# A change to a kernel

A Trainium2 kernel in raw Bass. Each change is traced through the code before it is run; then its result is given, and at the end why.

## The inputs

From the reference program:

~~~python
D_MODEL = 1024
BATCH = 1
SEQ = 512
DEPTH = 2
MEM_LEN = 256
D_FF = ((8 * D_MODEL // 3 + 255) // 256) * 256
D_MIX = D_MODEL
W_A = 3 * D_MIX // 8
W_B = 3 * D_MIX // 8
W_C = D_MIX - W_A - W_B
RG_BLOCK = 64
RG_HEADS = W_A // RG_BLOCK
RG_CONV_K = 4
RG_C = 8.0
GLA_HEADS = 4
GLA_DV = W_B // GLA_HEADS
GLA_DK = GLA_DV // 2
GLA_RANK = 16
GLA_TAU = 16.0
GLA_CHUNK = 64
CONV_K = 31
CONV_GROUPS = 4
XA_HEADS = 4
XA_HEAD_DIM = D_MODEL // XA_HEADS
ALPHA = (2.0 * DEPTH) ** 0.25
BETA = (8.0 * DEPTH) ** -0.25
EPS = 1e-5
SPLIT_SIZES = (W_A, W_A, GLA_HEADS * GLA_DK, GLA_HEADS * GLA_DK, W_B, W_B, GLA_RANK, 2 * W_C)
N_IN_COLS = 2 * W_A + 2 * GLA_HEADS * GLA_DK + 2 * W_B + GLA_RANK + 2 * W_C
kernel_name = "hybrid_rglru_gla_conformer_deepnorm"
~~~

The reference program's inputs, by name, type and shape:

~~~text
x: float32 [1, 512, 1024]
mem: float32 [1, 256, 1024]
ffn1_w_in: float32 [2, 1024, 5632]
ffn1_w_out: float32 [2, 2816, 1024]
ln1_g: float32 [2, 1024]
ln1_b: float32 [2, 1024]
mix_w_in: float32 [2, 1024, 2448]
rg_conv_w: float32 [2, 4, 384]
rg_conv_b: float32 [2, 384]
rg_w_r: float32 [2, 6, 64, 64]
rg_b_r: float32 [2, 384]
rg_w_i: float32 [2, 6, 64, 64]
rg_b_i: float32 [2, 384]
rg_lambda: float32 [2, 384]
gla_w_gate: float32 [2, 16, 192]
gla_b_gate: float32 [2, 192]
gla_norm_g: float32 [2, 96]
cv_dw_w: float32 [2, 31, 256]
cv_dw_b: float32 [2, 256]
cv_gn_g: float32 [2, 256]
cv_gn_b: float32 [2, 256]
mix_w_out: float32 [2, 1024, 1024]
ln2_g: float32 [2, 1024]
ln2_b: float32 [2, 1024]
xa_w_q: float32 [2, 1024, 1024]
xa_w_kv: float32 [2, 1024, 2048]
xa_w_o: float32 [2, 1024, 1024]
ln3_g: float32 [2, 1024]
ln3_b: float32 [2, 1024]
ffn2_w_in: float32 [2, 1024, 5632]
ffn2_w_out: float32 [2, 2816, 1024]
ln4_g: float32 [2, 1024]
ln4_b: float32 [2, 1024]
~~~

## The kernel

This version passes the check below. Parts that the changes do not touch are left out, as marked.

~~~python
import concourse.bass as bass
from concourse import mybir
from contextlib import ExitStack
F32 = mybir.dt.float32
F32R = mybir.dt.float32r
U32 = mybir.dt.uint32
ALU = mybir.AluOpType
ACT = mybir.ActivationFunctionType
AX = mybir.AxisListType
LAYERS = 2
SEQ = 512
D = 1024
MEM = 256
D_FF = 2816
P = 128
KT = D // P
FT = D_FF // P
TT = SEQ // P
ALPHA = (2.0 * LAYERS) ** 0.25
EPS = 1e-5
W_A, W_B, W_C = 384, 384, 256
AT, CT = W_A // P, W_C // P
RG_K, CONV_K = 4, 31
HEADS, DK, DV, RANK, CHUNK = 4, 48, 96, 16, 64
NCHUNK = SEQ // CHUNK
LR_ROW = DV
DVT = 3
MIXK = AT + HEADS + CT
# ... lines 29 to 47 stand in the diff
    return (layer * SLOTS + s) % SPLIT
HALF = SEQ // 2
HALVES = (slice(0, HALF), slice(HALF, SEQ))
BY_HALVES = (True, False, True, True)
# ... lines 52 to 63 left out
def x_count(layer, n, k, h=0):
# ... lines 65 to 81 left out
NC_ = 897
MIX_STEPS = [("xa", 0, 0, None), ("xa", 1, 1, None), ("xa", 2, 0, ("xa", 0)),
             ("cg", 0, 1, ("xa", 1)), ("ca", 0, 2, None), ("k", 0, 0, ("xa", 2)),
             ("k", 1, 1, ("cg", 0)), ("q", 0, 0, ("k", 0)), ("q", 1, 1, ("k", 1)),
# ... lines 86 to 98 stand in the diff
        return 3
    return HEADS if s - S_MIX in [MIX_SLOT["g", j] for j in range(DVT)] else 1
def raw_count(n):
    return 16 * sum(pieces(i % SLOTS) for i in range(n % RAW, n + 1, RAW))
# ... lines 103 to 106 left out
EV = {e: n + 1 for n, e in enumerate(EVAC)}
MIX_ORDER = [("r", 0), ("r", 1), ("r", 2), ("h", 0), ("h", 1), ("h", 2), ("h", 3),
             ("c", 0), ("c", 1)]
MIXED = [("r", 0), ("r", 1), ("r", 2), ("h", 0), ("h", 1), ("h", 2), ("c", 0), ("c", 1)]
# ... lines 111 to 113 left out
U_SPACE = 1088
SHIFT = U_SPACE + KT * MEM - 6 * SEQ
U_BANK = (6, 7, 4, 5)
def hybrid_decoder(nc, x_in, mem_in, consts_in, vecs_in, mats_in, w_in1, w_out1, w_in2, w_out2,
                   w_mix, w_v, w_mixout, w_kv, w_q, w_o, out):
    ctx = ExitStack()
    with ctx:
        def sb(name, shape, dt=F32):
            return ctx.enter_context(nc.sbuf_tensor(name, shape, dt))
        def sem(name):
            return ctx.enter_context(nc.semaphore(name))
        x = sb("x", [P, KT, SEQ])
        act_hi = sb("act_hi", [P, KT, SEQ], F32R)
        act_lo = sb("act_lo", [P, KT, SEQ], F32R)
        raw = sb("raw", [P, RAW, UNITS * P])
        w_hi = sb("w_hi", [P, SPLIT, UNITS * P], F32R)
        w_lo = sb("w_lo", [P, SPLIT, UNITS * P], F32R)
# ... lines 131 to 140 left out
        with ExitStack() as part:
            h_hi = part.enter_context(nc.sbuf_tensor("h_hi", [P, FT, SEQ], F32R))
            h_lo = part.enter_context(nc.sbuf_tensor("h_lo", [P, FT, SEQ], F32R))
        with ExitStack() as part:
            tmp = part.enter_context(nc.sbuf_tensor("tmp", [P, 2 * FT * SEQ], F32))
        def overlay(name, at, shape):
            with ExitStack() as part:
                part.enter_context(nc.sbuf_tensor("before_" + name, [P, at], F32))
                return part.enter_context(nc.sbuf_tensor(name, shape, F32R))
# ... lines 150 to 159 left out
        region_end = ctx.enter_context(nc.sbuf_tensor("region", [P, 2 * FT * SEQ], F32))
        psum = ctx.enter_context(nc.psum_tensor("psum", [P, 8, SEQ], F32))
# ... lines 162 to 166 left out
        def bank(b, rows=P, cols=SEQ):
            return psum[0:rows, b, 0:cols]
# ... lines 169 to 188 left out
        mem_raw = tmp[:, U_SPACE:U_SPACE + KT * MEM].rearrange("p (k m) -> p k m", k=KT)
# ... lines 190 to 217 left out
        def mixed_tile(k):
            kind, i = MIXED[k]
            return {"r": XC, "c": CC, "h": OO}[kind][i]
        consts_loaded = sem("consts_loaded")
        x_loaded = [sem(f"x_loaded{part}") for part in range(4)]
        vectors_loaded, mem_loaded = sem("vectors_loaded"), sem("mem_loaded")
        raw_loaded = [sem(f"raw_loaded{j}") for j in range(RAW)]
        w_hi_made = sem("w_hi_made")
        slot_split = sem("slot_split")
        slot_multiplied = sem("slot_multiplied")
# ... lines 228 to 230 left out
        gate_silu = sem("gate_silu")
        h_made = sem("h_made")
        h_split = sem("h_split")
# ... lines 234 to 239 left out
        half_done = sem("half_done")
# ... lines 241 to 249 left out
        rg_scanned = sem("rg_scanned")
# ... lines 251 to 282 left out
        def _(sp):
            def begin(layer, s):
                n = layer * SLOTS + s
                if n >= RAW:
                    sp.wait_ge(slot_split, n - RAW + 1)
                return raw[:, n % RAW, 0:slot_width(s)], raw_loaded[n % RAW]
            def rows(dram, n):
                return dram[bass.ds(n, 1)].rearrange("a p n -> (a p) n")
            def by_tile(t):
                return t.rearrange("p (k c) -> p k c", c=P)
            def load(dram, layer, s, i, per_layer):
                to, loaded = begin(layer, s)
                sp.dma_start(to, rows(dram, layer * per_layer + i)).then_inc(loaded, 16)
# ... lines 296 to 301 stand in the diff
                to, loaded = begin(layer, s)
                to, key, low = by_tile(to), by_tile(mix_tile(layer, "k", 0)), by_tile(
                    mix_tile(layer, "g", 0))
                sp.dma_start(to[:, :, 0:DK], key[:, :, 0:DK]).then_inc(loaded, 16)
                sp.dma_start(to[:, :, CHUNK:P], key[:, :, CHUNK:P]).then_inc(loaded, 16)
                sp.dma_start(to[:, :, DK:CHUNK],
                             low[:, :, LR_ROW:LR_ROW + RANK]).then_inc(loaded, 16)
            def head_gates(layer, s, j):
                to, loaded = begin(layer, s)
                for h in range(HEADS):
                    sp.dma_start(by_tile(to)[:, :, h * 32:(h + 1) * 32],
                                 by_tile(mix_tile(layer, "g", h))[:, :, j * 32:(j + 1) * 32]
                                 ).then_inc(loaded, 16)
            def mixed_weights(layer, s, m):
                to, loaded = begin(layer, s)
                src = rows(w_mixout, layer * KT + m)
                sp.dma_start(to[:, 0:AT * P], src[:, 0:AT * P]).then_inc(loaded, 16)
                for h in range(HEADS):
                    sp.dma_start(by_tile(to[h * 32:(h + 1) * 32, AT * P:(AT + DVT) * P]),
                                 src[0:DV, (AT + h) * P:(AT + h + 1) * P].rearrange(
                                     "(j i) c -> i j c", j=DVT)).then_inc(loaded, 16)
                sp.dma_start(to[:, (AT + DVT) * P:MIXT * P],
# ... lines 324 to 338 stand in the diff
                        head_gates(layer, S_MIX + s, i)
                    else:
                        load(w_mix, layer, S_MIX + s, MIX_AT[kind, i], len(MIX_TILES))
                stage(w_kv, layer, S_K, 8, 16)
                for m in range(KT):
                    mixed_weights(layer, S_MIXOUT + m, m)
                stage(w_kv, layer, S_V, 8, 16, 8)
# ... lines 346 to 352 stand in the diff
                    sp.dma_start(out[:, k:k + 2, HALVES[h]],
                                 x[:, k:k + 2, HALVES[h]]).then_inc(out_stored, 16)
            sp.wait_ge(out_stored, 128)
        @block.gpsimd
        def _(pool):
            def split(layer, s):
                n = layer * SLOTS + s
                pool.wait_ge(w_hi_made, n + 1)
                width = slot_width(s)
                nc.gpsimd.tensor_tensor(w_lo[:, n % SPLIT, 0:width], raw[:, n % RAW, 0:width],
                                        w_hi[:, n % SPLIT, 0:width].bitcast(F32),
                                        ALU.subtract).then_inc(slot_split, 1)
            def split_first_x():
                for k in range(KT):
                    pool.wait_ge(x_hi_made, k + 1)
                    nc.gpsimd.tensor_tensor(act_lo[:, k, :], x[:, k, :],
                                            act_hi[:, k, :].bitcast(F32),
                                            ALU.subtract).then_inc(x_split, 1)
            def split_x(layer, n, h, k):
                cols = HALVES[h]
                pool.wait_ge(x_hi_made, x_count(layer, n, k + 1, h))
                nc.gpsimd.tensor_tensor(act_lo[:, k:k + 2, cols], x[:, k:k + 2, cols],
                                        act_hi[:, k:k + 2, cols].bitcast(F32),
# ... lines 376 to 386 stand in the diff
            for layer in range(0, LAYERS):
                if layer == 0:
                    slots(layer, 0, 2)
# ... lines 390 to 398 stand in the diff
                    nc.gpsimd.tensor_tensor(act_lo[:, k, :], mixed_tile(k),
                                            act_hi[:, k, :].bitcast(F32),
# ... lines 401 to 407 stand in the diff
                nc.tensor.matmul(o, a_hi, b_hi, start=start, stop=False)
                nc.tensor.matmul(o, a_hi, b_lo, start=False, stop=False)
                return nc.tensor.matmul(o, a_lo, b_hi, start=False, stop=stop)
            def weight(r, u):
                return w_hi[:, r, u * P:(u + 1) * P], w_lo[:, r, u * P:(u + 1) * P]
            def act(k):
                return act_hi[:, k, :], act_lo[:, k, :]
            def hi_ready(layer, s):
                pe.wait_ge(w_hi_made, layer * SLOTS + s + 1)
            def slot_ready(layer, s):
                pe.wait_ge(slot_split, layer * SLOTS + s + 1)
            def tile_of(layer, s, o, operand, n, start=True, stop=True, hi_arrived=None,
                        lo_arrived=None):
                r = ring(layer, s)
                hi_ready(layer, s)
                for k in range(n):
                    hi = weight(r, k)[0]
                    b_hi, b_lo = operand(k)
                    if hi_arrived:
                        hi_arrived(k)
                    nc.tensor.matmul(o, hi, b_hi, start=start and k == 0, stop=False)
                    if lo_arrived:
                        lo_arrived(k)
                    nc.tensor.matmul(o, hi, b_lo, start=False, stop=False)
                slot_ready(layer, s)
                for k in range(n):
                    last = nc.tensor.matmul(o, weight(r, k)[1], operand(k)[0],
                                            start=False, stop=stop and k == n - 1)
                last.then_inc(slot_multiplied, 1)
            def tokens_of(layer, s, n, outs, a_hi, a_lo, width, k0, summed=None):
                r = ring(layer, s)
                hi_ready(layer, s)
                for u in range(n):
                    for t, o in enumerate(outs):
                        for a in (a_hi, a_lo):
                            nc.tensor.matmul(o, a[:, k0 + u, t * P:(t + 1) * P],
                                             w_hi[:, r, u * width:(u + 1) * width],
                                             start=k0 + u == 0 and a is a_hi, stop=False)
                slot_ready(layer, s)
                for t, o in enumerate(outs):
                    for u in range(n):
                        last = nc.tensor.matmul(o, a_hi[:, k0 + u, t * P:(t + 1) * P],
                                                w_lo[:, r, u * width:(u + 1) * width],
                                                start=False, stop=k0 + u == KT - 1)
                    if summed and t < len(outs) - 1:
                        last.then_inc(summed, 1)
                last.then_inc(slot_multiplied, 1)
            def first_pair(layer, s, n, hi_arrived, lo_arrived, act=act):
                slot_ready(layer, s)
                slot_ready(layer, s + 1)
                for k in range(n):
                    hi_arrived(k)
                    b_hi, b_lo = act(k)
                    for j in range(2):
                        for part in range(2):
                            nc.tensor.matmul(bank(j), weight(ring(layer, s + j), k)[part], b_hi,
                                             start=k == 0 and part == 0, stop=False)
                    lo_arrived(k)
                    for j in range(2):
                        last = nc.tensor.matmul(bank(j), weight(ring(layer, s + j), k)[0], b_lo,
                                                start=False, stop=k == n - 1)
                        if k == n - 1:
                            last.then_inc(slot_multiplied, 1)
# ... lines 471 to 476 left out
            def first_pair_by_halves(layer, s, x_layer, n):
                def hi_by_hi(g, k, cols, start=False):
                    nc.tensor.matmul(psum[:, g, cols], weight(ring(layer, s + g), k)[0],
                                     act_hi[:, k, cols],
                                     start=start, stop=False)
                def lo_by_hi(g, k, cols):
                    nc.tensor.matmul(psum[:, g, cols], weight(ring(layer, s + g), k)[1],
                                     act_hi[:, k, cols],
                                     start=False, stop=False)
                def hi_by_lo(g, k, cols, stop=False):
                    return nc.tensor.matmul(psum[:, g, cols], weight(ring(layer, s + g), k)[0],
                                            act_lo[:, k, cols],
                                            start=False, stop=stop)
                def x_hi(h, k):
                    pe.wait_ge(x_hi_made, x_count(x_layer, n, k + 1, h))
                def x_lo(h, k):
                    pe.wait_ge(x_split, x_count(x_layer, n, k + 1, h))
                a, b = HALVES
                hi_ready(layer, s)
                for k in range(0, 4, 2):
# ... lines 497 to 499 left out
                    slot_ready(layer, s)
                    for u in range(k, k + 2):
                        lo_by_hi(0, u, a)
                stats_rest(x_layer, n, 1)
                hi_ready(layer, s + 1)
# ... lines 505 to 517 left out
                slot_ready(layer, s + 1)
# ... lines 519 to 541 left out
                hi_by_lo(0, KT - 1, b, stop=True).then_inc(slot_multiplied, 1)
# ... lines 543 to 546 left out
                last.then_inc(slot_multiplied, 1)
            def column_means(o, sources, cols, start, stop):
                for source in sources:
                    last = nc.tensor.matmul(o, average, source[:, cols],
                                            start=start and source is sources[0],
                                            stop=stop and source is sources[-1])
# ... lines 553 to 569 left out
            def ffn(layer, f, n):
                base = layer * (2 * FT) + f * FT
                def pair(i):
                    s = S_IN[f] + 2 * i
                    if i >= 2:
                        pe.wait_ge(gate_silu, base + i - 1)
                        pe.wait_ge(h_made, base + i - 1)
                    for g in range(2):
                        tile_of(layer, s + g, bank(2 * (i % 2) + g), act, KT)
                if f == 0 and layer == 0:
                    first_pair(layer, S_IN[f], KT, *first_x())
                elif f == 0:
                    first_pair_by_halves(layer, S_IN[f], layer - 1, 3)
                else:
                    first_pair_by_halves(layer, S_IN[f], layer, 2)
# ... lines 585 to 631 stand in the diff
                for m in range(m0, m1):
                    if m >= 2:
                        pe.wait_ge(z_added, z_count(layer, n, m - 2))
                    tile_of(layer, s0 + m, bank(m % 2), act, units)
            def mixer(layer):
                E = layer * EVACS
                def project(kind, i):
                    free = BANK_FREE[kind, i]
                    if free:
                        pe.wait_ge(evac, E + EV[free])
                    if kind == "ca":
                        pe.wait_ge(xc_ready, layer * AT + AT)
                    tile_of(layer, S_MIX + MIX_SLOT[kind, i], bank(MIX_BANK[kind, i]), act, KT)
# ... lines 645 to 656 left out
                        last = nc.tensor.matmul(
                            bank(6 + g), mats[0:CHUNK, (2 * AT + g) * P:][:, 0:P],
                            KK[0][0:CHUNK, :], start=True, stop=True)
                    last.then_inc(gla_gate_ready, 1)
# ... lines 661 to 670 stand in the diff
                    for t in range(TT):
                        for g in range(2):
                            last = nc.tensor.transpose(
                                psum[:, 6 + t // 2,
# ... lines 675 to 738 left out
                def memory_key(m):
# ... lines 740 to 745 left out
                    tile_of(layer, S_K + m, bank((m + 1) % 2, P, MEM),
                            lambda k: (mem_hi[:, k, :], mem_lo[:, k, :]), KT)
                first_pair_by_halves(layer, S_MIX, layer, 0)
# ... lines 749 to 793 left out
                tile_of(layer, S_MIXOUT, bank(0), act, MIXT,
                        hi_arrived=lambda k: pe.wait_ge(mixed_hi, layer * MIXT + k + 1),
                        lo_arrived=mixed_lo)
                out_rest(layer, S_MIXOUT, 1, MIXT, act, 1, KT)
            def attention(layer):
                def memory_values(half, s):
                    tokens_of(layer, S_V + 4 * half + s, 2,
                              [bank(V_BANK[half] + m) for m in range(2)],
# ... lines 802 to 811 left out
                def q_tile(m):
                    if m >= 2:
                        pe.wait_ge(q_split, layer * KT + m - 1)
                    if m == 0:
                        pe.wait_ge(kv_read, layer * 12 + 11)
                        tile_of(layer, S_Q, bank(0), act, KT, True, True, *x_arrived(layer, 1))
# ... lines 818 to 820 left out
                    tile_of(layer, S_Q + m, bank(m % 2), act, KT)
# ... lines 822 to 873 left out
                first_pair(layer, S_AO, KT, context_arrived,
                           lambda k: pe.wait_ge(ctx_split, layer * KT + k + 1), ctx_operand)
                out_rest(layer, S_AO, 2, KT, ctx_operand, 2, KT - 2)
                def half_hi(m, o, cols):
                    for k in range(KT):
                        w = weight(ring(layer, S_AO + m), k)[0]
                        nc.tensor.matmul(o, w, q_hi[:, k, cols], start=k == 0, stop=False)
                        nc.tensor.matmul(o, w, q_lo[:, k, cols], start=False, stop=False)
                def half_lo(m, o, cols):
                    for k in range(KT):
                        last = nc.tensor.matmul(o, weight(ring(layer, S_AO + m), k)[1],
# ... lines 885 to 888 left out
                for m in range(KT - 2, KT):
                    pe.wait_ge(z_added, z_count(layer, 2, m - 2))
                    hi_ready(layer, S_AO + m)
                    half_hi(m, psum[:, m % 2, a], a)
                    slot_ready(layer, S_AO + m)
                    half_lo(m, psum[:, m % 2, a], a).then_inc(half_done, 1)
# ... lines 895 to 897 left out
                half_lo(KT - 2, psum[:, 2, b], b).then_inc(slot_multiplied, 1)
                stats_first(layer, 2, 1)
                half_hi(KT - 1, psum[:, 3, b], b)
                half_lo(KT - 1, psum[:, 3, b], b).then_inc(slot_multiplied, 1)
# ... lines 902 to 907 left out
        def _(act):
            A = nc.scalar.activation
            def vec(c, rows=P):
                return vecs[0:rows, c:c + 1]
            for part in range(4):
                act.dma_start(x[:, 2 * part:2 * part + 2, :],
                              x_in[:, 2 * part:2 * part + 2, :]).then_inc(x_loaded[part], 16)
            act.dma_start(consts[:, :], consts_in).then_inc(consts_loaded, 16)
# ... lines 916 to 928 stand in the diff
            w_hi_of(1)
# ... lines 930 to 935 stand in the diff
                    act.wait_ge(z_summed, sum_count(layer, n, m - 2))
                A(zsq(m)[:, cols], x[:, m, cols], ACT.Square).then_inc(z_squared, 1)
            def root_table():
                A(small[:, 46:47], small[:, 47:48], ACT.Abs_reciprocal_sqrt)
# ... lines 940 to 952 left out
            def scaled(layer, n, k):
                affine(layer, n, k, slice(0, SEQ))
                act.drain()
                A(act_hi[:, k, :], x[:, k, :], ACT.Copy).then_inc(x_hi_made, 1)
            def scaled_pair(layer, n, h, k):
# ... lines 958 to 961 left out
                    last.then_inc(x_finished, 2)
                    return
                act.drain()
                A(act_hi[:, k:k + 2, cols], x[:, k:k + 2, cols], ACT.Copy).then_inc(x_hi_made, 2)
# ... lines 966 to 982 stand in the diff
                s0 = layer * SLOTS + S_IN[f]
                for i in range(FT):
                    w_hi_of(s0 + 2 * i + SPLIT)
                    if i >= 2:
                        act.wait_ge(h_made, base + i - 1)
                    A(work[:, i % 2, :], bank(2 * (i % 2)), ACT.Silu).then_inc(gate_silu, 1)
                    w_hi_of(s0 + 2 * i + 1 + SPLIT)
                    if f == 0 and i in (4, 5):
                        decay_rates(layer, i - 4)
# ... lines 992 to 1002 stand in the diff
                def l(n):
                    return lam[:, n * AT:(n + 1) * AT]
                if part == 0:
                    act.wait_ge(vectors_loaded, (layer + 1) * VECTOR_LOADS * 16)
# ... lines 1007 to 1015 left out
            def mixer(layer):
                def read(kind, i):
                    step(layer, S_MIX + MIX_SLOT[kind, i])
                    return bank(MIX_BANK[kind, i])
                def l(n):
                    return lam[:, n * AT:(n + 1) * AT]
                def rg_sigmoids(t):
                    for g, (dst, c) in enumerate(((RR, V_BR), (II, V_BI))):
# ... lines 1024 to 1048 left out
                def memory_key(m):
                    step(layer, S_K + m)
                    A(k_st[:, m, :], bank((m + 1) % 2, P, MEM), ACT.Copy).then_inc(kv_read, 1)
                def hi(k):
                    kind, i = MIXED[k]
                    if kind == "r":
                        act.wait_ge(rg_mixed, layer * AT + i + 1)
                    if kind == "h":
                        act.wait_ge(head_mixed, layer * DVT + i + 1)
                    A(act_hi[:, k, :], mixed_tile(k), ACT.Copy).then_inc(mixed_hi, 1)
                for t in range(AT):
                    A(xa_pad[:, t, RG_K - 1:], read("xa", t), ACT.Copy).then_inc(evac, 1)
                A(CC[0], read("cg", 0), ACT.Sigmoid).then_inc(evac, 1)
                step(layer, S_MIX + MIX_SLOT["ca", 0])
                rg_sigmoids(0)
                rg_sigmoids(1)
                A(KK[0], read("k", 0), ACT.Copy).then_inc(evac, 1)
# ... lines 1066 to 1072 left out
                A(KK[1], read("k", 1), ACT.Copy).then_inc(evac, 1)
# ... lines 1074 to 1083 left out
                A(QQ[0], read("q", 0), ACT.Copy).then_inc(evac, 1)
                for t in range(AT):
                    A(RR[t], TH[t], ACT.Sqrt).then_inc(rg_factors, 1)
                for g in range(2):
                    act.wait_ge(gla_cum, layer * 2 + g + 1)
                    A(EB[g], bank(6 + g), ACT.Exp, scale=1 / 16)
                    A(KI[g], bank(6 + g), ACT.Exp, scale=-1 / 16)
                    if g:
                        A(QQ[1], read("q", 1), ACT.Copy).then_inc(evac, 1)
# ... lines 1093 to 1103 stand in the diff
                A(GG[1], read("g", 1), ACT.Silu).then_inc(evac, 1)
                act.wait_ge(gla_qk, layer * 2 + 2)
                A(GG[2], read("g", 2), ACT.Silu).then_inc(evac, 1)
                act.wait_ge(score_ready, layer * 2 + 2)
                act.wait_ge(mem_loaded, layer * 16 + 16)
                A(mem_hi, mem_raw, ACT.Copy).then_inc(mem_hi_made, 1)
                act.wait_ge(rg_scanned, layer * AT + AT)
# ... lines 1111 to 1140 left out
                for m in range(KT):
                    step(layer, S_MIXOUT + m)
                    square(layer, 1, m, m, slice(0, SEQ))
            def attention(layer):
                step(layer, S_V)
                step(layer, S_V + 1)
                square_of_mean(layer, 1, 0)
                root(layer, 1, 0)
                for k in range(KT):
                    if k in (0, 1, 3, 5):
                        step(layer, S_V + 2 + (k + 1) // 2)
                    scaled(layer, 1, k)
                    if k == 4:
                        for m in range(2):
                            A(v_st[:, m, 0:SEQ], bank(V_BANK[0] + m), ACT.Copy).then_inc(kv_read, 1)
                step(layer, S_V + 6)
                act.wait_ge(v_summed, layer * 2 + 2)
                A(v_st[:, 0, SEQ:], bank(V_BANK[1]), ACT.Copy).then_inc(kv_read, 1)
                step(layer, S_V + 7)
                A(v_st[:, 1, SEQ:], bank(V_BANK[1] + 1), ACT.Copy).then_inc(kv_read, 1)
                act.wait_ge(kv_split, layer * 2 + 2)
                def q_tile(m):
                    step(layer, S_Q + m)
                    A(q_hi[:, m, :], bank(m % 2), ACT.Copy).then_inc(q_hi_made, 1)
# ... lines 1165 to 1175 left out
                def turned(h):
# ... lines 1177 to 1179 left out
                    A(pT_hi[:, :, :], psum[:, 4:6, :], ACT.Copy).then_inc(pT_hi_made, 1)
                def context(h):
                    for e in range(2):
                        act.wait_ge(ctx_ready, layer * KT + 2 * h + e + 1)
                        A(q_hi[:, 2 * h + e, :], bank(6 + e), ACT.Copy).then_inc(ctx_hi_made, 1)
# ... lines 1185 to 1199 left out
                for m in range(KT - 2):
                    step(layer, S_AO + m)
# ... lines 1202 to 1207 left out
                scaled_by_halves(layer, 2, layer * SLOTS + S_IN[1], square_b)
# ... lines 1209 to 1229 left out
        def _(dve):
# ... lines 1231 to 1240 left out
            def vec(c, rows=P):
                return vecs[0:rows, c:c + 1]
            def done(layer, s):
                dve.wait_ge(slot_multiplied, layer * SLOTS + s + 1)
            def residual(layer, n, s0, per_tile, alpha, between=None):
                dve.drain()
                V.memset(work[:, 0:2, :], 0.0)
                for m in range(WHOLE[n]):
                    if between and m in between:
                        between[m]()
                    done(layer, s0 + (m + 1) * per_tile - 1)
                    V.scalar_tensor_tensor(x[:, m, :], x[:, m, :], alpha, bank(m % 2), ALU.mult,
                                           ALU.add).then_inc(z_added, 1)
                    if m == KT - 1:
                        return
                    dve.drain()
                    V.tensor_tensor(zsum, zsum, x[:, m, :], ALU.add)
                    dve.wait_ge(z_squared, z_count(layer, n, m))
                    V.tensor_tensor(zsqsum, zsqsum, zsq(m), ALU.add).then_inc(z_summed, 1)
# ... lines 1260 to 1315 left out
            def ffn(layer, f, n):
                base = layer * (2 * FT) + f * FT
                for i in range(FT):
                    h, hi, lo = work[:, 2 + i % 2, :], h_hi[:, i, :], h_lo[:, i, :]
                    done(layer, S_IN[f] + 2 * i + 1)
                    dve.wait_ge(gate_silu, base + i + 1)
                    V.tensor_tensor(h, work[:, i % 2, :], bank(2 * (i % 2) + 1),
                                    ALU.mult).then_inc(h_made, 1)
                    dve.drain()
                    V.tensor_copy(hi, h)
                    dve.drain()
# ... lines 1327 to 1338 stand in the diff
                def l(n):
                    return lam[:, n * AT:(n + 1) * AT]
                dve.wait_ge(lam_log, layer + 1)
                V.tensor_scalar(l(4), l(1), 2.0, None, ALU.add)
# ... lines 1343 to 1363 left out
            def mixer(layer):
# ... lines 1365 to 1379 left out
                def gated_input(t):
                    done(layer, S_MIX + MIX_SLOT["ca", t])
# ... lines 1382 to 1397 left out
                def scanned(t):
# ... lines 1399 to 1406 left out
                    V.tensor_tensor_scan(XC[t], TH[t], RR[t], 0.0, ALU.mult,
                                         ALU.add).then_inc(rg_scanned, 1)
# ... lines 1409 to 1460 left out
                def split_memory():
                    dve.wait_ge(mem_hi_made, layer + 1)
                    V.tensor_tensor(mem_lo, mem_raw, mem_hi.bitcast(F32),
# ... lines 1464 to 1516 left out
                for k in range(AT, MIXT):
                    dve.wait_ge(mixed_hi, layer * MIXT + k + 1)
                    V.tensor_tensor(act_lo[:, k, :], mixed_tile(k), act_hi[:, k, :].bitcast(F32),
# ... lines 1520 to 1527 left out
                residual(layer, 1, S_MIXOUT, 1, ALPHA, {3: keys_hi, 5: keys_lo})
            def attention(layer):
                norm(layer, 1, EPS)
                for k in range(KT):
                    dve.wait_ge(x_hi_made, x_count(layer, 1, k))
                    V.tensor_tensor(act_lo[:, k, :], x[:, k, :], act_hi[:, k, :].bitcast(F32),
# ... lines 1534 to 1582 left out
                residual(layer, 2, S_AO, 1, ALPHA)
                for m in range(KT - 2, KT):
                    dve.wait_ge(half_done, layer * HALF_TILES + HALF_BASE[2] + m - KT + 3)
                    half_added(m, m % 2, HALVES[0], ALPHA)
                def added_b():
                    for m in range(KT - 2, KT):
                        done(layer, S_AO + m)
                        half_added(m, m - KT + 4, HALVES[1], ALPHA)
# ... lines 1591 to 1596 left out
def kernel(**inputs):
# ... lines 1598 to 1601 left out
    L = LAYERS
# ... lines 1603 to 1607 left out
    def ffn_in(w):
        w = w.reshape(L, KT, P, 2, FT, P).transpose(0, 4, 3, 2, 1, 5)
        return np.ascontiguousarray(w).reshape(L * 2 * FT, P, KT * P)
    def ffn_out(w):
        w = w.reshape(L, 2, FT // 2, P, KT, P).transpose(0, 4, 1, 3, 2, 5)
        return np.ascontiguousarray(w).reshape(L * 2 * KT, P, FT // 2 * P)
# ... lines 1614 to 1628 left out
    w_mix = tiles(np.concatenate([parts[n][:, :, i * P:(i + 1) * P] for n, i, _, _ in MIX_TILES], 2))
    w_v = np.ascontiguousarray(v.reshape(L, 2, 4, P, W_B).transpose(0, 1, 3, 2, 4)).reshape(
        L * 2, P, 4 * W_B)
    mo = np.zeros((L, MIXK * P, D), f32)
    src = a["mix_w_out"]
    for n, (kind, i) in enumerate(MIX_ORDER):
        rows, at = {"r": (P, i * P), "h": (DV, W_A + i * DV), "c": (P, W_A + W_B + i * P)}[kind]
        mo[:, n * P:n * P + rows] = src[:, at:at + rows]
# ... lines 1637 to 1658 left out
    for g_, n in enumerate(("rg_w_r", "rg_w_i")):
# ... lines 1660 to 1676 left out
    arrays = {
        "x_in": features(a["x"][0]), "mem_in": features(a["mem"][0]), "consts_in": consts,
        "vecs_in": vecs, "mats_in": mats,
        "w_in1": ffn_in(a["ffn1_w_in"]), "w_out1": ffn_out(a["ffn1_w_out"]),
        "w_in2": ffn_in(a["ffn2_w_in"]), "w_out2": ffn_out(a["ffn2_w_out"]),
        "w_mix": w_mix, "w_v": w_v, "w_mixout": tiles(mo, MIXK), "w_kv": w_kv,
# ... lines 1683 to 1685 left out
    args = [nc.dram_tensor(n, t.shape, mybir.dt.from_np(t.dtype), kind="ExternalInput").ap()
            for n, t in arrays.items()]
    out = nc.dram_tensor("out", (P, KT, SEQ), F32, kind="ExternalOutput").ap()
# ... lines 1689 to 1692 left out
~~~

## The check

Each version is built for the chip and then run in the instruction-level simulator with its race detector on. The run must end, and the outputs must be finite and agree with the reference within bounds. A version can fail by a data race, a semaphore race, a deadlock, NaN or inf, wrong values, a read of memory that it has not written, or a refusal by the build. The simulator fills memory that was never written with NaN and refuses most reads of bytes that still belong to an earlier tile.

## Change 1, to the kernel above

~~~diff
--- before.py
+++ after.py
@@ -29,19 +29,28 @@
 MIXT = AT + DVT + CT
 XH, XD = 4, 256
 XSCALE = XD ** -0.5
-UNITS = 12
-RAW, SPLIT = 4, 2
-S_IN = (0, 119)
-S_OUT = (44, 163)
-S_MIX, S_K, S_MIXOUT, S_V, S_Q, S_AO = 60, 79, 87, 95, 103, 111
-SLOTS = 179
-V_SLOT = 11
-MIX_SLOTS, MEM_SLOT = 19, 16
+UNITS = 8
+RAW, SPLIT = 4, 4
+OUT_UNITS = (0, 8, 15, 22)
+OUT_SLOTS = len(OUT_UNITS) - 1
+V_SLOT, V_SLOTS = 11, 4
+MIX_SLOTS = 17 + V_SLOTS
+S_IN = (0, 44 + KT * OUT_SLOTS + MIX_SLOTS + 40)
+S_OUT = (S_IN[0] + 44, S_IN[1] + 44)
+S_MIX = S_OUT[0] + KT * OUT_SLOTS
+S_K = S_MIX + MIX_SLOTS
+S_MIXOUT, S_V, S_Q, S_AO = S_K + 8, S_K + 16, S_K + 24, S_K + 32
+SLOTS = S_OUT[1] + KT * OUT_SLOTS
+def out_part(s):
+    if S_OUT[0] <= s < S_MIX:
+        return (s - S_OUT[0]) % OUT_SLOTS
+    return (s - S_OUT[1]) % OUT_SLOTS if s >= S_OUT[1] else None
 def slot_width(s):
-    if S_OUT[0] <= s < S_MIX or s >= S_OUT[1]:
-        return FT // 2 * P
-    if S_MIX + V_SLOT <= s < S_MIX + V_SLOT + 2:
-        return 4 * W_B
+    r = out_part(s)
+    if r is not None:
+        return (OUT_UNITS[r + 1] - OUT_UNITS[r]) * P
+    if S_MIX + V_SLOT <= s < S_MIX + V_SLOT + V_SLOTS:
+        return KT // V_SLOTS * W_B
     return KT * P
 TOTAL = LAYERS * SLOTS
 def ring(layer, s):
@@ -86,13 +95,15 @@
              ("cg", 1, 0, ("q", 0)), ("ca", 1, 3, None), ("g", 0, 1, ("q", 1)),
              ("g", 1, 0, ("cg", 1)), ("g", 2, 1, ("g", 0)), ("ya", 0, 0, ("g", 1)),
              ("ya", 1, 1, ("g", 2)), ("ya", 2, 0, ("ya", 0))]
-MIX_SLOT = {(k, i): n if n < V_SLOT else n + 2 for n, (k, i, _, _) in enumerate(MIX_STEPS)}
+MIX_SLOT = {(k, i): n if n < V_SLOT else n + V_SLOTS for n, (k, i, _, _) in enumerate(MIX_STEPS)}
 MIX_BANK = {(k, i): b for k, i, b, _ in MIX_STEPS}
 BANK_FREE = {(k, i): w for k, i, _, w in MIX_STEPS}
 MIX_TILES = [(k, i, None, None) for k, n in (("xa", 3), ("ya", 3), ("k", 2), ("q", 2), ("g", 4),
                                              ("ca", 2), ("cg", 2)) for i in range(n)]
 MIX_AT = {(k, i): n for n, (k, i, _, _) in enumerate(MIX_TILES)}
 def pieces(s):
+    if out_part(s) == 1:
+        return 2
     if S_MIXOUT <= s < S_V:
         return 2 + HEADS
     if s - S_MIX == MIX_SLOT["k", 0]:
@@ -296,6 +307,19 @@
             def stage(dram, layer, s0, n, per_layer=None, first=0):
                 for i in range(n):
                     load(dram, layer, s0 + i, first + i, per_layer or n)
+            def hidden_weights(dram, layer, s0):
+                half = FT // 2
+                for m in range(KT):
+                    for r in range(OUT_SLOTS):
+                        to, loaded = begin(layer, s0 + OUT_SLOTS * m + r)
+                        u0, u1 = OUT_UNITS[r:r + 2]
+                        for p in range(2):
+                            a, b = max(u0, p * half), min(u1, (p + 1) * half)
+                            if a < b:
+                                sp.dma_start(to[:, (a - u0) * P:(b - u0) * P],
+                                             rows(dram, (layer * KT + m) * 2 + p)[
+                                                 :, (a - p * half) * P:(b - p * half) * P]
+                                             ).then_inc(loaded, 16)
             def mix_tile(layer, kind, i):
                 return rows(w_mix, layer * len(MIX_TILES) + MIX_AT[kind, i])
             def first_keys(layer, s):
@@ -324,15 +348,15 @@
                              src[:, (AT + HEADS) * P:MIXK * P]).then_inc(loaded, 16)
             for layer in range(0, LAYERS):
                 stage(w_in1, layer, S_IN[0], 44)
-                stage(w_out1, layer, S_OUT[0], 16)
+                hidden_weights(w_out1, layer, S_OUT[0])
                 for s in range(MIX_SLOTS):
-                    if V_SLOT <= s < V_SLOT + 2:
-                        load(w_v, layer, S_MIX + s, s - V_SLOT, 2)
+                    if V_SLOT <= s < V_SLOT + V_SLOTS:
+                        to, loaded = begin(layer, S_MIX + s)
+                        v, width = s - V_SLOT, slot_width(S_MIX + s)
+                        sp.dma_start(to, rows(w_v, layer * 2 + v // 2)[
+                            :, v % 2 * width:(v % 2 + 1) * width]).then_inc(loaded, 16)
                         continue
-                    if s == MEM_SLOT:
-                        sp.wait_ge(rg_scanned, layer * AT + AT)
-                        sp.dma_start(mem_raw, mem_in).then_inc(mem_loaded, 16)
-                    kind, i = MIX_STEPS[s if s < V_SLOT else s - 2][0:2]
+                    kind, i = MIX_STEPS[s if s < V_SLOT else s - V_SLOTS][0:2]
                     if (kind, i) == ("k", 0):
                         first_keys(layer, S_MIX + s)
                     elif kind == "g":
@@ -346,7 +370,7 @@
                 stage(w_q, layer, S_Q, 8)
                 stage(w_o, layer, S_AO, 8)
                 stage(w_in2, layer, S_IN[1], 44)
-                stage(w_out2, layer, S_OUT[1], 16)
+                hidden_weights(w_out2, layer, S_OUT[1])
             for h in range(2):
                 for k in range(0, KT, 2):
                     sp.wait_ge(x_finished, h * KT + k + 2)
@@ -376,11 +400,11 @@
                                         ALU.subtract).then_inc(x_split, 2)
             def after_norm(layer, s, x_layer, n):
                 split(layer, s)
-                split_x(x_layer, n, 0, 0)
                 split(layer, s + 1)
                 for h in range(2):
-                    for k in range(0 if h else 2, KT, 2):
+                    for k in range(0, KT, 2):
                         split_x(x_layer, n, h, k)
+                    split(layer, s + 2 + h)
             def slots(layer, s0, s1):
                 for s in range(s0, s1):
                     split(layer, s)
@@ -390,9 +414,9 @@
                     split_first_x()
                 else:
                     after_norm(layer, 0, layer - 1, 3)
-                slots(layer, 2, S_MIX)
+                slots(layer, 4 if layer else 2, S_MIX)
                 after_norm(layer, S_MIX, layer, 0)
-                slots(layer, S_MIX + 2, S_K + 2)
+                slots(layer, S_MIX + 4, S_K + 2)
                 for k in range(AT):
                     split(layer, S_K + 2 + k)
                     pool.wait_ge(mixed_hi, layer * MIXT + k + 1)
@@ -401,7 +425,7 @@
                                             ALU.subtract).then_inc(mixed_split, 1)
                 slots(layer, S_K + 2 + AT, S_IN[1])
                 after_norm(layer, S_IN[1], layer, 2)
-                slots(layer, S_IN[1] + 2, SLOTS)
+                slots(layer, S_IN[1] + 4, SLOTS)
         @block.tensor
         def _(pe):
             def passes(o, a_hi, a_lo, b_hi, b_lo, start, stop):
@@ -585,47 +609,52 @@
                 for i in range(1, FT):
                     pair(i)
                 def hidden(r):
-                    return lambda u: (h_hi[:, FT // 2 * r + u, :], h_lo[:, FT // 2 * r + u, :])
+                    return lambda u: (h_hi[:, OUT_UNITS[r] + u, :], h_lo[:, OUT_UNITS[r] + u, :])
                 for m in range(KT - 1):
+                    if m == 0:
+                        pe.wait_ge(gate_silu, base + FT - 1)
+                        pe.wait_ge(h_made, base + FT - 1)
                     if m >= 2:
                         pe.wait_ge(z_added, z_count(layer, n, m - 2))
-                    for r in range(2):
-                        pe.wait_ge(h_split, base + (r + 1) * FT // 2)
-                        tile_of(layer, S_OUT[f] + 2 * m + r, bank(m % 2), hidden(r), FT // 2,
-                                r == 0, r == 1)
-                def hi_passes(r, u0, u1, o, cols):
-                    for u in range(u0, u1):
-                        w, v = weight(ring(layer, s + r), u)[0], FT // 2 * r + u
+                    for r in range(OUT_SLOTS):
+                        pe.wait_ge(h_split, base + OUT_UNITS[r + 1])
+                        tile_of(layer, S_OUT[f] + OUT_SLOTS * m + r, bank(m % 2), hidden(r),
+                                OUT_UNITS[r + 1] - OUT_UNITS[r],
+                                r == 0, r == OUT_SLOTS - 1)
+                def units(r):
+                    return OUT_UNITS[r + 1] - OUT_UNITS[r]
+                def hi_passes(r, o, cols):
+                    for u in range(units(r)):
+                        w, v = weight(ring(layer, s + r), u)[0], OUT_UNITS[r] + u
                         nc.tensor.matmul(o, w, h_hi[:, v, cols], start=v == 0, stop=False)
                         nc.tensor.matmul(o, w, h_lo[:, v, cols], start=False, stop=False)
                 def lo_passes(r, o, cols):
-                    for u in range(FT // 2):
-                        v = FT // 2 * r + u
+                    for u in range(units(r)):
+                        v = OUT_UNITS[r] + u
                         last = nc.tensor.matmul(o, weight(ring(layer, s + r), u)[1], h_hi[:, v, cols],
                                                 start=False, stop=v == FT - 1)
                     return last
                 m = KT - 1
-                s = S_OUT[f] + 2 * m
+                s = S_OUT[f] + OUT_SLOTS * m
                 a, b = HALVES
                 pe.wait_ge(z_added, z_count(layer, n, m - 2))
                 o = psum[:, m % 2, a]
-                hi_ready(layer, s)
-                hi_passes(0, 0, FT // 2, o, a)
-                slot_ready(layer, s)
-                lo_passes(0, o, a)
-                hi_ready(layer, s + 1)
-                hi_passes(1, 0, FT // 2, o, a)
-                slot_ready(layer, s + 1)
-                lo_passes(1, o, a).then_inc(half_done, 1)
+                for r in range(OUT_SLOTS):
+                    hi_ready(layer, s + r)
+                    hi_passes(r, o, a)
+                    slot_ready(layer, s + r)
+                    last = lo_passes(r, o, a)
+                last.then_inc(half_done, 1)
                 o = psum[:, 3, b]
-                hi_passes(0, 0, 4, o, b)
+                hi_passes(0, o, b)
+                lo_passes(0, o, b).then_inc(slot_multiplied, 1)
                 stats_first(layer, n, 0)
                 stats_rest(layer, n, 0)
-                hi_passes(0, 4, FT // 2, o, b)
-                lo_passes(0, o, b).then_inc(slot_multiplied, 1)
-                hi_passes(1, 0, FT // 2, o, b)
+                hi_passes(1, o, b)
+                lo_passes(1, o, b).then_inc(slot_multiplied, 1)
+                hi_passes(2, o, b)
                 stats_first(layer, n, 1)
-                lo_passes(1, o, b).then_inc(slot_multiplied, 1)
+                lo_passes(2, o, b).then_inc(slot_multiplied, 1)
                 if layer == LAYERS - 1 and f == 1:
                     stats_rest(layer, n, 1)
             def out_rest(layer, s0, n, units, act, m0, m1):
@@ -661,10 +690,10 @@
                 def values():
                     pe.wait_ge(rg_gate_read, layer * 6 + 6)
                     pe.wait_ge(gla_exp, layer * 2 + 2)
-                    for s in range(2):
-                        tokens_of(layer, S_MIX + V_SLOT + s, 4,
+                    for s in range(V_SLOTS):
+                        tokens_of(layer, S_MIX + V_SLOT + s, KT // V_SLOTS,
                                   [bank(4 + t, P, W_B) for t in range(TT)],
-                                  act_hi, act_lo, W_B, s * 4)
+                                  act_hi, act_lo, W_B, s * (KT // V_SLOTS))
                 def turned_keys():
                     pe.wait_ge(evac, E + EV["v", 3])
                     pe.wait_ge(gla_qk, layer * 2 + 2)
@@ -916,13 +945,14 @@
             act.wait_ge(eps_set, 1)
             A(small[:, 46:47], small[:, 47:48], ACT.Silu)
             def w_hi_of(n):
+                if n >= TOTAL:
+                    return
                 if n >= SPLIT:
                     act.wait_ge(slot_multiplied, n - SPLIT + 1)
-                if n < TOTAL:
-                    act.wait_ge(raw_loaded[n % RAW], raw_count(n))
-                    width = slot_width(n % SLOTS)
-                    A(w_hi[:, n % SPLIT, 0:width], raw[:, n % RAW, 0:width],
-                      ACT.Copy).then_inc(w_hi_made, 1)
+                act.wait_ge(raw_loaded[n % RAW], raw_count(n))
+                width = slot_width(n % SLOTS)
+                A(w_hi[:, n % SPLIT, 0:width], raw[:, n % RAW, 0:width],
+                  ACT.Copy).then_inc(w_hi_made, 1)
             def step(layer, s):
                 w_hi_of(layer * SLOTS + s + SPLIT)
             w_hi_of(0)
@@ -930,6 +960,8 @@
             for k in range(KT):
                 act.wait_ge(x_loaded[k // 2], 16)
                 A(act_hi[:, k, :], x[:, k, :], ACT.Copy).then_inc(x_hi_made, 1)
+            w_hi_of(2)
+            w_hi_of(3)
             def square(layer, n, m, part, cols):
                 act.wait_ge(z_added, z_count(layer, n, part))
                 if m >= 2:
@@ -966,17 +998,19 @@
             def scaled_by_halves(layer, n, next_s, square_b):
                 square_of_mean(layer, n, 0)
                 root(layer, n, 0)
-                w_hi_of(next_s)
+                if n != 2:
+                    w_hi_of(next_s + 1)
                 scaled_pair(layer, n, 0, 0)
                 scaled_pair(layer, n, 0, 2)
                 square_b()
-                w_hi_of(next_s + 1)
+                w_hi_of(next_s + 2)
                 square_of_mean(layer, n, 1)
                 scaled_pair(layer, n, 0, 4)
                 root(layer, n, 1)
                 scaled_pair(layer, n, 0, 6)
                 for k in range(0, KT, 2):
                     scaled_pair(layer, n, 1, k)
+                w_hi_of(next_s + 3)
                 silu_table()
             def ffn(layer, f, n):
                 base = layer * (2 * FT) + f * FT
@@ -992,11 +1026,11 @@
                 root_table()
                 s0 = layer * SLOTS + S_OUT[f]
                 for m in range(KT - 1):
-                    for r in range(2):
-                        w_hi_of(s0 + 2 * m + r + SPLIT)
+                    for r in range(OUT_SLOTS):
+                        w_hi_of(s0 + OUT_SLOTS * m + r + SPLIT)
                     square(layer, n, m, m, slice(0, SEQ))
                 square(layer, n, KT - 1, KT - 1, HALVES[0])
-                scaled_by_halves(layer, n, s0 + 16,
+                scaled_by_halves(layer, n, s0 + KT * OUT_SLOTS,
                                  lambda: square(layer, n, KT - 1, KT, HALVES[1]))
             def decay_rates(layer, part):
                 lm = vecs[:, V_LAM:V_LAM + AT]
@@ -1093,11 +1127,13 @@
                     A(GP[g], GP[g], ACT.Exp, scale=1 / 16).then_inc(gla_exp, 1)
                 A(CC[1], read("cg", 1), ACT.Sigmoid).then_inc(evac, 1)
                 step(layer, S_MIX + MIX_SLOT["ca", 1])
-                for s in range(2):
+                for s in range(V_SLOTS):
                     step(layer, S_MIX + V_SLOT + s)
                 for t in range(TT):
                     A(v_tok[:, t, :], bank(4 + t, P, W_B), ACT.Copy).then_inc(evac, 1)
                 A(GG[0], read("g", 0), ACT.Silu).then_inc(evac, 1)
+                act.wait_ge(rg_scanned, layer * AT + AT)
+                act.dma_start(mem_raw, mem_in).then_inc(mem_loaded, 16)
                 act.wait_ge(ktok_ready, layer + 1)
                 A(k_tok[:, :, :].rearrange("p t e -> p (t e)"),
                   psum[:, 6:8, :].rearrange("p b s -> p (b s)"), ACT.Copy).then_inc(ktok_read, 1)
@@ -1327,12 +1363,12 @@
                     V.tensor_tensor(lo, h, hi.bitcast(F32), ALU.subtract).then_inc(h_split, 1)
                     if f == 0 and i == 5:
                         decay_rates(layer)
-                residual(layer, n, S_OUT[f], 2, 2 * ALPHA)
+                residual(layer, n, S_OUT[f], OUT_SLOTS, 2 * ALPHA)
                 m = KT - 1
                 dve.wait_ge(half_done, layer * HALF_TILES + HALF_BASE[n] + 1)
                 half_added(m, m % 2, HALVES[0], 2 * ALPHA)
                 def added_b():
-                    done(layer, S_OUT[f] + 2 * KT - 1)
+                    done(layer, S_OUT[f] + OUT_SLOTS * KT - 1)
                     half_added(m, 3, HALVES[1], 2 * ALPHA)
                 norm_by_halves(layer, n, 4 * EPS, added_b)
             def decay_rates(layer):
~~~

### Trace

1. Hunks in order.
 - Constants: UNITS 12→8, SPLIT 2→4, RAW stays 4; the slot map, `out_part` and `slot_width` change. This touches `raw`, `w_hi`, `w_lo`.
 - `MIX_SLOT` shifts by `V_SLOTS`; `pieces` gains an out case.
 - SP: `hidden_weights`; values in four slots; the `mem_raw` load leaves SP.
 - Pool: `after_norm` splits four slots, with ranges starting at +4.
 - PE: the out projection takes three slots per tile, with a new `gate_silu`/`h_made` wait; the last tile is reordered; values are summed over four slots.
 - ACT: `w_hi_of` returns early at TOTAL; slots 2 and 3 come up front; `scaled_by_halves` and ffn counts change; the `mem_raw` DMA is issued from ACT.
 - DVE: three slots per tile in `residual` and `added_b`.

2. Space per partition. Before: raw 4·12·512 = 24576 B, w_hi and w_lo 2·12·512 = 12288 B each, total 49152. After: 16384 + 2·(4·8·512) = 49152. Unchanged, so no space refusal.

3. Slot map: S_OUT[0]=44, S_MIX=44+24=68, MIX_SLOTS=21, S_K=89, S_MIXOUT=97, S_V=105, S_Q=113, S_AO=121, S_IN[1]=129, S_OUT[1]=173, SLOTS=197. The 17 MIX_STEPS give ca1 index 10, values 11..14, g0 15, ya2 20. Widths: out 8, 7, 7 units; values 2·384=768 elements; others 1024. All fit 1024.

4. Do the DMA counts match `raw_count`? With half=11: r=0 gives units 0..8, one piece (p=1 has a=11, b=8, skipped). r=1 gives 8..11 and 11..15, two pieces. r=2 gives 15..22 from p=1. `pieces` returns 2 only for part 1, so the counts agree. Source row `(layer * KT + m) * 2 + p` matches the `ffn_out` layout; piece two of r=1 lands at to[3P:7P] from source [0:4P], as it should. Values: v=3 reads row layer·2+1, columns 768:1536, which are k=6,7; `tokens_of` uses k0=6. Start occurs only at k0+u=0, stop at 7. Correct.

5. Is `w_hi_of` called once per slot, in order? Start: 0,1,2,3. ffn: 2i+4 and 2i+5, ending at 47. Out: 44+3m+r+4, from 48 to 68. Then `scaled_by_halves` with next_s=68 makes 69, 70, 71. The mixer's first `step` makes 72. In attention, `step(S_AO+5)` makes 121+9=130=next_s+1; n==2 skips that call and makes 131, 132. ffn 2 starts at 133. No gap or repeat.

6. Can the deeper ring deadlock? `step(s)` waits slot_multiplied s+1, then raw_loaded for s+4, whose load waits slot_split s+1. PE multiplied slot s only after `slot_ready`, so that split is already done. No cycle forms inside the ring. Pool reads w_hi and raw before PE's `slot_ready`, and ACT overwrites w_hi only after slot_multiplied; w_lo is written after w_hi_made. Reuse of all three buffers is ordered.

7. `after_norm`: split(s+1) needs next_s+1, which ACT makes before the first pair. split(s+2) needs the copy after `square_b`; that waits on z_added, hence on DVE `added_b` and PE's last slot, none of which needs a later Pool split. The printed PE line `stats_rest(x_layer, n, 1)` precedes the s+1 matmuls, for which w_hi is already made. split(s+3) follows the half-b pairs and needs ACT's last call, which waits for the final old slot; its partial sums already fed the second statistics. x_split increments keep their order: half a, 0,2,4,6, then half b.

8. Last out tile, m=7, layer 0: slots 65,66,67. The half-a passes take all three without incrementing slot_multiplied; half b increments once per slot. w_hi for 65 is made at m=5,r=2, and 66,67 at m=6,r=0,1, waiting on slots 61..63. A ring of four holds three live slots. ACT's call for 69 waits slot 65, incremented before `stats_first(layer, n, 0)`. `done` for tile m is slot 44+3m+2. h_split waits 8, 15, 22 match the units read.

9. Does earlier w_hi remove an implicit PSUM order? Before, w_hi for slot 44 was made in ACT's i=21 trip, after Silu of i=20. Now it is made in the i=20 trip itself at 2·20+4, before that Silu, so PE could enter bank 0 early. The added `gate_silu, base + FT - 1` and `h_made` waits require 21 of 22 items, so banks 0 and 1 of pair 20 have been read. Bank 3 is used at the end, after h_split 22. This one closes.

10. Other banks. `project` has evac waits from BANK_FREE: each reuse of bank 0 or 1 names its previous occupant. ca0 takes bank 2, last used in ffn work finished before the norm; ca1 takes bank 3, and both wait for xc_ready. q tile 0 waits kv_read 11, q tiles from m=2 q_split, out tiles from m=2 z_added. For S_MIXOUT+1 in bank 1, key 6's copy was formerly implied by w_hi; its predecessor in bank 0 must follow key 7's copy, which is later on ACT. The line guarding that is left out. For S_V+4, w_hi is now made at step(S_V), after the eighth `square`, which waits on the DVE bank reads.

11. Early return at TOTAL drops waits only in the last ffn. The call for m=6,r=2 hits TOTAL; the following `square` waits z_added, which follows `done` of the same slot. `square_b` likewise covers the last slot. Before n==2's first pair a wait on slot S_AO+6 disappears, but the pair writes x and act_hi in half a, after the statistics; the printed AO half passes read q_hi and q_lo. No unordered access shows.

12. `mem_raw` DMA on ACT: a legal issuer, as the Trainium skill's DMA page names ACT an HWDGE queue; DRAM to SBUF, 16 per load, and the consumer still waits layer·16+16. Is the overwrite ordered? Formerly SP had rg_scanned plus slot_split up to S_MIX+11. ACT now has rg_scanned plus slot_multiplied through S_MIX+15, which implies those splits and, through w_hi_made of slot 15 made in step(S_MIX+11), completion of ACT's GP exponentials. Issue order is not being relied on. CC[1], v_tok and GG[0] were formerly unordered against this DMA, hence disjoint from it.

13. Can ACT's new rg_scanned wait hang? Formerly step(g1) needed w_hi of old slot 16, whose load sat behind SP's rg_scanned wait, so ACT already could not pass g1 without the scans. The wait now stands one action earlier, before the k_tok copy. It would hang only if something that DVE needs before its third scan waits for ktok_read, directly or through PE. The scan inputs shown, TH and the rg_factors of RR, precede on ACT. The DVE lines that fix this order are left out.

14. Forecast weighing. Ring counts, DMA pieces, slot numbering and matmul flags close. The riskiest new access is out tile 0 entering bank 0 ahead of Silu, closed by `pe.wait_ge(gate_silu, base + FT - 1)`. Remaining doubt: a PSUM order once implied by w_hi in unprinted lines (possible race), then the ktok_read order (possible deadlock). No printed line fails; a pass is expected.

Verdict before the run: it passes the check (chance of passing: 77 in 100).

### Result

The version passed the check. It also gave the right result on a Trainium2 chip.

## Why change 1 passed

A near version failed with a data race:

~~~text
PsumBankConflict: PSUM bank conflict (core 0): PE WRITE(psum) and the earlier Activation READ(psum) both use PSUM bank 0, partitions 0-31, and nothing orders them: the earlier instruction is Activation instruction #94 and engine PE is only synchronized with Activation instructions through #93.
Prior Instruction I-14108 : ACT Activation wait:S[h_made]>=19 out=[dt.float32@work_set:[[2048, 128], [1, 512]]] in=[dt.float32@psum_set:[[4096, 128], [1, 512]], 0, 1, 0] func=ActivationFunctionType.Silu  update:S[gate_silu]++1
[cut]
~~~

From that version to this one:

~~~diff
--- before.py
+++ after.py
@@ -35,5 +35,5 @@
 OUT_SLOTS = len(OUT_UNITS) - 1
 V_SLOT, V_SLOTS = 11, 4
-MIX_SLOTS, MEM_SLOT = 16 + V_SLOTS + 1, 14 + V_SLOTS
+MIX_SLOTS = 17 + V_SLOTS
 S_IN = (0, 44 + KT * OUT_SLOTS + MIX_SLOTS + 40)
 S_OUT = (S_IN[0] + 44, S_IN[1] + 44)
@@ -357,7 +357,4 @@
                             :, v % 2 * width:(v % 2 + 1) * width]).then_inc(loaded, 16)
                         continue
-                    if s == MEM_SLOT:
-                        sp.wait_ge(rg_scanned, layer * AT + AT)
-                        sp.dma_start(mem_raw, mem_in).then_inc(mem_loaded, 16)
                     kind, i = MIX_STEPS[s if s < V_SLOT else s - V_SLOTS][0:2]
                     if (kind, i) == ("k", 0):
@@ -615,4 +612,7 @@
                     return lambda u: (h_hi[:, OUT_UNITS[r] + u, :], h_lo[:, OUT_UNITS[r] + u, :])
                 for m in range(KT - 1):
+                    if m == 0:
+                        pe.wait_ge(gate_silu, base + FT - 1)
+                        pe.wait_ge(h_made, base + FT - 1)
                     if m >= 2:
                         pe.wait_ge(z_added, z_count(layer, n, m - 2))
@@ -1133,4 +1133,6 @@
                     A(v_tok[:, t, :], bank(4 + t, P, W_B), ACT.Copy).then_inc(evac, 1)
                 A(GG[0], read("g", 0), ACT.Silu).then_inc(evac, 1)
+                act.wait_ge(rg_scanned, layer * AT + AT)
+                act.dma_start(mem_raw, mem_in).then_inc(mem_loaded, 16)
                 act.wait_ge(ktok_ready, layer + 1)
                 A(k_tok[:, :, :].rearrange("p t e -> p (t e)"),
~~~

The easiest place to break is output tile 0 entering PSUM bank 0. With `SPLIT` 4, ACT's first `w_hi_of` in trip i makes slot 2i+4, so slot 44, the first output slot, is made at i=20, before that trip's `A(work[:, i % 2, :], bank(2 * (i % 2)), ACT.Silu)` reads bank 0. In the kernel before, `SPLIT` was 2: slot 44 was made at i=21, after that Silu, so `hi_ready` ordered the read by accident.

PE's other waits fall short. The last pair waits only for `gate_silu` 20, covering trips 0 to 19, and the first `h_split` wait asks for 8. `pe.wait_ge(gate_silu, base + FT - 1)` asks for 21 and covers trip 20; the matching `h_made` wait covers DVE's read of bank 1.

The near version lacks both waits. Its message names ACT's bank 0 read as a Silu waiting `h_made` >= 19, which is i=20 in layer 0, instruction #94, with PE synchronized only through #93. The PE write is not identified; output tile 0 is likely, and #93 is likely the copy for slot 44. The deciding rule is the message's: two engines may not use the same 32-partition quadrant of a PSUM bank unordered. The Trainium skill's PSUM page agrees and calls the overlap a hardware error.

The trace in hindsight. The forecast was right. Step 9 decided it, deriving the near version's race from the slot arithmetic: 2·20+4 = 44 ahead of the Silu of i=20, closed by the wait for 21 of 22. Steps 10 and 13 rested in part on left-out lines, the order of bank 1 at S_MIXOUT+1 and the order of `ktok_read` against the scans; step 12's disjointness was inferred from the earlier order. The simulator's pass shows no race or deadlock there in that run, and the chip gave the right result; neither prints the guarding lines.

To carry over. When a weight ring is deepened so that copies are made earlier, check each PSUM bank whose reuse was ordered only by the engine making the copy after its read, and find an explicit wait that covers the last reader.
